# A change to a kernel

A Trainium2 kernel in raw Bass. Each change is traced through the code before it is run; then its result is given, and at the end why.

## The inputs

From the reference program:

~~~python
D_MODEL = 1024
BATCH = 1
SEQ = 256
DEPTH = 2
PLE_DIM = 256
EPS = 1e-6
N_ATTN_HEADS = 8
N_BUCKETS = 32
MAX_DISTANCE = 128
SC_WIDTH = D_MODEL // 2
CONV_WIDTH = 3
SWA_HEADS = N_ATTN_HEADS
SWA_KV_HEADS = 2
SWA_HEAD_DIM = (D_MODEL // 2) // SWA_HEADS
SWA_WINDOW = 128
SWA_BLOCK = 128
SWA_Q_WIDTH = SWA_HEADS * SWA_HEAD_DIM
SWA_KV_WIDTH = SWA_KV_HEADS * SWA_HEAD_DIM
D_IN_EVEN = 3 * SC_WIDTH + SWA_Q_WIDTH + 2 * SWA_KV_WIDTH
MOBA_HEADS = N_ATTN_HEADS
MOBA_HEAD_DIM = D_MODEL // MOBA_HEADS
MOBA_BLOCK = 256
MOBA_TOPK = 3
MOBA_Q_CHUNK = 32
D_FF = ((8 * D_MODEL // 3 + 127) // 128) * 128
N_EXPERTS = 8
TOP_K = 2
D_FF_EXPERT = 7 * D_MODEL // 2
N_EVEN = (DEPTH + 1) // 2
N_ODD = DEPTH // 2
kernel_name = "hybrid_conv_swa_moba_moe_trunk"
_drawn_inputs = setup_inputs
def setup_inputs(seed: int = 0) -> dict:
    key = jax.random.key(seed)
    ks = iter(jax.random.split(key, 40))
    f32 = jnp.float32
    def dense(shape, fan_in):
        return jax.random.normal(next(ks), shape, f32) * (fan_in ** -0.5)
    def gain(shape):
        return 1.0 + 0.05 * jax.random.normal(next(ks), shape, f32)
    return {
        "x": jax.random.normal(next(ks), (BATCH, SEQ, D_MODEL), f32),
        "p": jax.random.normal(next(ks), (DEPTH, BATCH, SEQ, PLE_DIM), f32),
        "rel_bias": 0.5 * jax.random.normal(next(ks), (N_BUCKETS, N_ATTN_HEADS), f32),
        "final_norm": gain((D_MODEL,)),
        "e_norm_mix": gain((N_EVEN, D_MODEL)),
        "e_w_in": dense((N_EVEN, D_MODEL, D_IN_EVEN), D_MODEL),
        "e_conv_w": dense((N_EVEN, CONV_WIDTH, SC_WIDTH), CONV_WIDTH),
        "e_sinks": 0.5 * jax.random.normal(next(ks), (N_EVEN, SWA_HEADS), f32),
        "e_w_out": dense((N_EVEN, SC_WIDTH + SWA_Q_WIDTH, D_MODEL), SC_WIDTH + SWA_Q_WIDTH),
        "e_norm_ffn": gain((N_EVEN, D_MODEL)),
        "e_ffn_gate": dense((N_EVEN, D_MODEL, D_FF), D_MODEL),
        "e_ffn_up": dense((N_EVEN, D_MODEL, D_FF), D_MODEL),
        "e_ffn_down": dense((N_EVEN, D_FF, D_MODEL), D_FF),
        "e_norm_ple": gain((N_EVEN, D_MODEL)),
        "e_ple_gate": dense((N_EVEN, D_MODEL, D_MODEL), D_MODEL),
        "e_ple_proj": dense((N_EVEN, PLE_DIM, D_MODEL), PLE_DIM),
        "o_norm_mix": gain((N_ODD, D_MODEL)),
        "o_w_qkv": dense((N_ODD, D_MODEL, 3 * D_MODEL), D_MODEL),
        "o_w_o": dense((N_ODD, D_MODEL, D_MODEL), D_MODEL),
        "o_norm_ffn": gain((N_ODD, D_MODEL)),
        "o_router": dense((N_ODD, D_MODEL, N_EXPERTS), D_MODEL),
        "o_exp_gate": dense((N_ODD, N_EXPERTS, D_MODEL, D_FF_EXPERT), D_MODEL),
        "o_exp_up": dense((N_ODD, N_EXPERTS, D_MODEL, D_FF_EXPERT), D_MODEL),
        "o_exp_down": dense((N_ODD, N_EXPERTS, D_FF_EXPERT, D_MODEL), D_FF_EXPERT),
        "o_norm_ple": gain((N_ODD, D_MODEL)),
        "o_ple_gate": dense((N_ODD, D_MODEL, D_MODEL), D_MODEL),
        "o_ple_proj": dense((N_ODD, PLE_DIM, D_MODEL), PLE_DIM),
    }
def setup_inputs(seed=0):
    import zlib
    import numpy as np
    out = dict(_drawn_inputs(seed))
    spreads = {}
    factors = {'e_sinks': 4.742, 'o_norm_ple': 66.872, 'e_norm_ple': 3.262, 'o_norm_mix': 2.96}
    for name, (base, spread) in spreads.items():
        noise = np.random.default_rng([zlib.crc32(name.encode()), seed]).standard_normal(out[name].shape)
        drawn = base * np.exp(spread * noise) if base else spread * noise
        out[name] = jnp.asarray(drawn.astype(out[name].dtype))
    for name, factor in factors.items():
        out[name] = (out[name] * factor).astype(out[name].dtype)
    return out
~~~

## The kernel

This version passes the check below. Parts that the changes do not touch are left out, as marked.

~~~python
from contextlib import ExitStack
import numpy as np
import concourse.bass as bass
from concourse import mybir
F32 = mybir.dt.float32
F32R = mybir.dt.float32r
I32 = mybir.dt.int32
ALU = mybir.AluOpType
ACT = mybir.ActivationFunctionType
AX = mybir.AxisListType.X
P = 128
SEQ, D, HEADS, BUCKETS, PLE = 256, 1024, 8, 32, 256
TT = SEQ // P
KC = D // P
EPS = 1e-6
HALF = 512
# ... lines 17 to 22 left out
PAIRS = D_FF // (2 * P)
EXPERTS, TOP_K, D_FFE = 8, 2, 3584
BLOCKS = D_FFE // HALF
EXTRA = 3
JOBS = EXPERTS + EXTRA
TILE = 2048
RAW, SPLIT = 6, 3
Q0_T, KV_T, CONV_T = 0, 2, 3
OUT0_T = 9
FFN_T = 13
PLE0_T = FFN_T + 3 * PAIRS
QK_T = PLE0_T + 5
V_T = QK_T + 8
OUT1_T = V_T + 4
PROJ1_T = OUT1_T + 4
MOE_T = PROJ1_T + 1
JOB_TILES = 6 * BLOCKS
# ... lines 40 to 65 left out
def trunk(nc, x, p, rel_bias, final_norm, e_norm_mix, e_w_in, e_conv_w, e_sinks, e_w_out,
# ... lines 67 to 72 left out
    with ExitStack() as ctx:
        def sb(name, shape, dt=F32):
            return ctx.enter_context(nc.sbuf_tensor(name, shape, dt))
        def sem(name):
            return ctx.enter_context(nc.semaphore(name))
# ... lines 78 to 81 left out
        xn = sb("xn", [P, TT, D])
# ... lines 83 to 92 left out
        gain = sb("gain", [P, 2, D])
# ... lines 94 to 98 left out
        ssq = sb("ssq", [P, 4, TT])
        rstd = sb("rstd", [P, TT])
# ... lines 101 to 136 left out
        bank = [ctx.enter_context(nc.psum_tensor(f"bank{i}", [P, HALF], F32)) for i in range(8)]
        tile_loaded = [sem(f"tile_loaded{i}") for i in range(RAW)]
        hi_made, lo_made, tile_used = sem("hi_made"), sem("lo_made"), sem("tile_used")
        x_loaded, cst_loaded = sem("x_loaded"), sem("cst_loaded")
        diag_in_loaded, aux_loaded = sem("diag_in_loaded"), sem("aux_loaded")
        first_gain_loaded = sem("first_gain_loaded")
        gain_loaded = [sem("gain_loaded0"), sem("gain_loaded1")]
        diag_ready, diag_copied = sem("diag_ready"), sem("diag_copied")
        diag_stored = [sem("diag_stored0"), sem("diag_stored1")]
        bias_loaded = [sem("bias_loaded0"), sem("bias_loaded1")]
        taps_ready, taps_made = sem("taps_ready"), sem("taps_made")
        pT_ready, p_hi_made, p_lo_made = sem("pT_ready"), sem("p_hi_made"), sem("p_lo_made")
        r_hi_made, r_lo_made = sem("r_hi_made"), sem("r_lo_made")
        memsets_done = sem("memsets_done")
        h_ready, squares_made, xn_ready = sem("h_ready"), sem("squares_made"), sem("xn_ready")
        xT_ready, x_hi_made, x_lo_made = sem("xT_ready"), sem("x_hi_made"), sem("x_lo_made")
        vec_step = sem("vec_step")
        q0_made, kv0_made, c_made, b_made = sem("q0_made"), sem("kv0_made"), sem("c_made"), sem("b_made")
        conv_hi_made, conv_lo_made, conv_made = sem("conv_hi_made"), sem("conv_lo_made"), sem("conv_made")
        qkv1_made = sem("qkv1_made")
        scores_ready, negmax_ready, exp_made = sem("scores_ready"), sem("negmax_ready"), sem("exp_made")
        probs_ready, probT_ready, probT_made = sem("probs_ready"), sem("probT_ready"), sem("probT_made")
        oT_ready, oT_hi_made, oT_lo_made = sem("oT_ready"), sem("oT_hi_made"), sem("oT_lo_made")
        silu_made, hid_made = sem("silu_made"), sem("hid_made")
        hid_hi_made, hid_lo_made = sem("hid_hi_made"), sem("hid_lo_made")
        gated_made = sem("gated_made")
        sig_made, proj_made = sem("sig_made"), sem("proj_made")
        logits_ready, route_exp_ready, route_exp_made = sem("logits_ready"), sem("route_exp_ready"), sem("route_exp_made")
        chosen_ready, ranks_ready, jobs_ready = sem("chosen_ready"), sem("ranks_ready"), sem("jobs_ready")
        pick_made, gather_ready, xg_hi_made, xg_lo_made = sem("pick_made"), sem("gather_ready"), sem("xg_hi_made"), sem("xg_lo_made")
        job_read = sem("job_read")
        pickT_ready, place_made = sem("pickT_ready"), sem("place_made")
        e_silu_made, e_hid_made = sem("e_silu_made"), sem("e_hid_made")
# ... lines 170 to 175 stand in the diff
            return eng.value_load(job_int[0:1, 3:4], min_val=EXPERTS, max_val=JOBS)
        def each_job(eng, body):
            with eng.Fori(0, EXPERTS) as j:
                body(j)
            n = job_count(eng)
            with eng.If(n > EXPERTS):
                with eng.Fori(EXPERTS, n) as j:
# ... lines 183 to 189 left out
            return [v[:, g] for g in range(SWA_KV)]
        def head_out(layer, hd, dst):
            if layer == 0:
# ... lines 193 to 201 stand in the diff
                if slot is not None or n >= RAW:
                    sp.wait_ge(lo_made, n - RAW + 1)
                slot = n % RAW if slot is None else slot
                sp.dma_start(raw[:, slot].rearrange("p (c n) -> p c n", c=src.shape[1]), src)\
                  .then_inc(tile_loaded[slot], 16)
            def cols_of(w, c0, n, k0=0, k=KC):
                return w[k0 * P:(k0 + k) * P, c0:c0 + n].rearrange("(c p) n -> p c n", p=P)
            def rows_of(w, pair):
                return w[pair * 2 * P:(pair + 1) * 2 * P, :].rearrange("(c p) n -> p c n", p=P)
            for t in range(TT):
                sp.dma_start(h[:, t], x[0, t * P:(t + 1) * P, :]).then_inc(x_loaded, 16)
# ... lines 213 to 244 left out
            def expert(j, e):
# ... lines 246 to 249 left out
                with sp.Fori(1, BLOCKS) as b:
                    for i, (w, k) in halves:
                        load(base + 6 * b + (i - 2), w[e, b, :, k:k + 4], slot=(MOE_T + 4 + i) % RAW)
                    for i in range(2):
                        load(base + 6 * b + (i + 2), ed[e, 2 * b + (i - 2)], slot=(MOE_T + 8 + i) % RAW)
                for i in range(2):
                    load(base + (JOB_TILES - 2 + i), ed[e, 2 * BLOCKS - 2 + i], slot=(MOE_T + 4 + i) % RAW)
            with sp.Fori(0, EXPERTS) as j:
                expert(j, j)
            nj = job_count(sp)
            with sp.If(nj > EXPERTS):
                with sp.Fori(EXPERTS, nj) as j:
                    expert(j, sp.value_load(job_int[0:1, bass.ds(j - EXPERTS, 1)], min_val=0, max_val=EXPERTS - 1))
# ... lines 263 to 269 stand in the diff
        def _(pool):
            def load_gain(i):
                pool.dma_start(gain[:, i % 2], bass.AP(tensor=gains[i].tensor, offset=gains[i].offset, ap=[[0, P], [1, D]]))\
# ... lines 273 to 286 left out
            def load_bias(layer):
                pool.wait_ge(diag_stored[layer], 16)
                for first, col, n in ((P, 0, P), (0, P, 2 * P)):
                    pool.dma_start(bias[:, :, col:col + n],
                                   bass.AP(tensor=diag_dram.tensor, offset=layer * HEADS * P * DIAGS + P - 1 + first,
                                           ap=[[DIAGS - 1, P], [P * DIAGS, HEADS], [1, n]])).then_inc(bias_loaded[layer], 16)
            store_diagonals(0)
            load_bias(0)
            store_diagonals(1)
# ... lines 296 to 302 stand in the diff
            act.dma_start(gain[:, 0], bass.AP(tensor=gains[0].tensor, offset=gains[0].offset, ap=[[0, P], [1, D]]))\
               .then_inc(first_gain_loaded, 16)
            act.dma_start(cst[:, :], consts).then_inc(cst_loaded, 16)
            def split(n, slot=None, rounds=None):
                slot = n % RAW if slot is None else slot
                rounds = n // RAW if rounds is None else rounds
                act.wait_ge(tile_loaded[slot], 16 * rounds + 16)
                act.activation(w_hi[:, slot % SPLIT], raw[:, slot], ACT.Copy).then_inc(hi_made, 1)
            def load_table(use, function):
                act.activation(table_probe[:, use:use + 1], cst[0:1, 0:1], function)
            def step(n, slot=None, rounds=None):
                act.wait_ge(tile_used, n + 1)
                split(n + SPLIT if slot is None else None, None if slot is None else (slot + SPLIT) % RAW, rounds)
# ... lines 316 to 322 stand in the diff
                for g, half, t, b in norm_groups(i):
                    act.wait_ge(xT_ready, 4 * i + g + 1)
                    act.activation(x_hi[:, 4 * half:4 * half + 4, t * P:(t + 1) * P],
                                   b[:, :].rearrange("p (c t) -> p c t", c=4), ACT.Copy).then_inc(x_hi_made, 1)
            def attention(layer, extra):
                first = layer * HEADS
                def exponentials(hd):
                    a = first + hd
                    s, st = score[:, a % 2], stat[:, a % 2]
                    act.wait_ge(negmax_ready, a + 1)
                    act.activation(s[:, 0:P], s[:, 0:P], ACT.Exp, bias=st[:, 1, 0:1], accum_out=st[:, 2, 0:1])
                    if layer == 0:
                        act.activation(st[:, 3, :], st[:, 1, :], ACT.Exp, bias=sink[:, hd:hd + 1])
                    act.activation(s[:, P:DIAGS], s[:, P:DIAGS], ACT.Exp, bias=st[:, 1, 1:2],
                                   accum_out=st[:, 2, 1:2]).then_inc(exp_made, 1)
                def output(hd):
                    act.wait_ge(oT_ready, first + hd + 1)
# ... lines 340 to 342 left out
                for hd in range(HEADS):
# ... lines 344 to 348 left out
                    act.wait_ge(probT_ready, first + hd + 1)
                    act.activation(probT[:, hd % 2], bank[6][:, 0:DIAGS], ACT.Copy).then_inc(probT_made, 1)
                output(HEADS - 1)
            def split_q():
                for n in range(2):
                    act.wait_ge(tile_loaded[n], 16)
                    for dst, src in zip(by_group(w_hi[:, n], True), by_group(raw[:, n], False)):
                        ins = act.activation(dst, src, ACT.Copy)
                    ins.then_inc(hi_made, 1)
# ... lines 358 to 407 left out
            ffn_up(FFN_T, 0, FFN_T % RAW, (rounds(FFN_T), rounds(FFN_T + 1)))
            ffn_hidden(0)
            with act.Fori(0, (PAIRS - 1) // 2) as r:
                for u in range(2):
                    n = FFN_T + 2 + 3 * u
# ... lines 413 to 427 stand in the diff
                step(QK_T + i)
                dst = (q1T if i < 4 else k1T)[:, 2 * (i % 4):2 * (i % 4) + 2]
                act.activation(dst, bank[i % 4][:, :].rearrange("p (j t) -> p j t", j=2), ACT.Copy).then_inc(qkv1_made, 1)
            def beside1(hd):
                i = hd
                if hd >= 4:
                    if hd != 6:
                        step(OUT1_T + (0, 1, None, 2)[hd - 4])
# ... lines 436 to 449 left out
            def gathered(j):
                act.wait_ge(gather_ready, j + 1)
                for half in range(2):
                    act.activation(x_hi[:, 4 * half:4 * half + 4, 0:P],
                                   bank[4 + half][:, :].rearrange("p (c t) -> p c t", c=4), ACT.Copy).then_inc(xg_hi_made, 1)
            def expert(j):
                done = JOB_TILES * j
                def st(k, b=None):
                    n = MOE_T + k
                    r = (n + SPLIT) // RAW + (JOB_TILES // RAW) * j
                    if b is None:
                        step(n + done, n % RAW, r)
                    else:
                        step(n + done + 6 * b, n % RAW, r + b)
                def silu_of():
                    act.activation(silu, bank[0][:, :], ACT.Silu).then_inc(e_silu_made, 1)
                def hidT_of(b):
                    act.wait_ge(hidT_ready, BLOCKS * j + b + 1)
                    act.activation(hidT_hi, bank[2][:, :].rearrange("p (c t) -> p c t", c=4), ACT.Copy).then_inc(hidT_hi_made, 1)
                st(0)
                st(1)
# ... lines 471 to 486 stand in the diff
                for half in range(2):
                    act.activation(y_sb[:, half * HALF:(half + 1) * HALF], bank[6 + half][:, :], ACT.Copy).then_inc(y_made, 1)
            gathered(0)
            nj = each_job(act, expert)
            load_table(4, ACT.Sigmoid)
# ... lines 492 to 499 stand in the diff
        def _(pe):
            def three(dst, stat_hl, mov_hl, start, stop, tick=None):
                for i, (a, b) in enumerate(PASSES):
                    mm = pe.matmul(dst, stat_hl[a], mov_hl[b], start=start and i == 0, stop=stop and i == 2)
                if tick is not None:
                    mm.then_inc(tick, 1)
            def w_tile(slot, n):
                return [w[:, slot % SPLIT].rearrange("p (c n) -> p c n", n=n) for w in (w_hi, w_lo)]
            def both(pair, *at):
                return [t[at] for t in pair]
            XHL, MHL = (x_hi, x_lo), (m_hi, m_lo)
# ... lines 511 to 521 stand in the diff
                w = w_tile(n, 2 * P)
                for t in range(TT):
                    for k in range(KC):
# ... lines 525 to 543 stand in the diff
                    mm.then_inc(xT_ready, 1)
            def attention(layer, qT_of, kT_of, v_of, extra):
                def scores(hd):
# ... lines 547 to 567 left out
                for hd in range(HEADS):
# ... lines 569 to 573 left out
                    for c in range(3):
                        mm = pe.transpose(bank[6][:, c * P:(c + 1) * P], score[:, a % 2, c * P:(c + 1) * P], ident)
                    mm.then_inc(probT_ready, 1)
# ... lines 577 to 579 left out
            pe.wait_ge(cst_loaded, 16)
            norm(0)
            pe.wait_ge(diag_in_loaded, 48)
# ... lines 583 to 589 stand in the diff
                for j in range(4):
                    for k in range(4):
                        three(bank[j][:, 0:SEQ], both(w, ALL, k, slice(j * P, (j + 1) * P)), both(XHL, ALL, 4 * i + k), (i, k) == (0, 0), (i, k) == (1, 3),
                              tile_used if (j, k) == (3, 3) else None)
# ... lines 594 to 596 left out
            for l in range(2):
                for c in range(2):
                    for t in range(TT):
                        mm = pe.transpose(bank[6 + l][:, c * SEQ + t * P:c * SEQ + (t + 1) * P],
                                          p_raw[:, l, t, c * P:(c + 1) * P], ident)
                mm.then_inc(pT_ready, 1)
# ... lines 603 to 605 left out
            for k in range(KC):
                three(bank[4][:, 0:SEQ], both(w, ALL, k, slice(0, P)), both(XHL, ALL, k), k == 0, k == KC - 1)
            token_tile(KV_T, 5, P, P, tile_used)
            pe.wait_ge(kv0_made, 2)
            pe.wait_ge(q0_made, 4)
            def group(hd):
                return slice(SWA_D * (hd // 4), SWA_D * (hd // 4) + SWA_D)
            def out_tile(i):
                if i == 0:
# ... lines 615 to 621 stand in the diff
                elif hd % 2:
                    out_tile(hd // 2 - 2)
            def conv_tile(hd):
# ... lines 625 to 628 left out
                up_tile(CONV_T + hd, hd % 4)
# ... lines 630 to 632 left out
            attention(0, lambda hd: q0T[group(hd), hd % 4], lambda hd: k0T[group(hd)],
                      lambda hd: [v0[:, t, group(hd)] for t in range(TT)], beside)
            out_tile(2)
# ... lines 636 to 661 stand in the diff
                    pe.wait_ge(silu_made, 2 * r + (1 + u))
                    up_tile(n + 6 * r, 0, n)
                    pe.wait_ge(hid_made, 2 * r + (1 + u))
                    up_tile(n + 1 + 6 * r, 1, n + 1)
                    pe.wait_ge(hid_lo_made, 2 * r + (1 + u))
                    acc_down(n + 2 + 6 * r, HHL, n + 2, False)
            pe.wait_ge(hid_lo_made, PAIRS)
# ... lines 669 to 691 stand in the diff
                    token_tile(V_T + hd, hd, 0, 2 * P, tile_used)
                elif hd != 6:
                    out_tile((0, 1, None, 2)[hd - 4])
# ... lines 695 to 697 left out
            norm(4)
            pe.wait_ge(x_lo_made, 20)
# ... lines 700 to 713 left out
            def gather(j):
                pe.wait_ge(pick_made, j + 1)
                for c in range(KC):
                    for t in range(TT):
                        mm = pe.matmul(bank[4 + c // 4][:, (c % 4) * P:(c % 4 + 1) * P], xn[:, t, c * P:(c + 1) * P],
                                       pick[:, t], start=t == 0, stop=t == TT - 1)
                mm.then_inc(gather_ready, 1)
            def scatter(j):
                pe.wait_ge(y_made, 2 * j + 2)
                pe.wait_ge(place_made, j + 1)
                for q in range(4):
                    pe.matmul(bank[2 + q][:, :], place[:, (q // 2) * P:(q // 2 + 1) * P],
                              y_sb[:, (q % 2) * HALF:(q % 2 + 1) * HALF], start=True, stop=True).then_inc(scatter_ready, 1)
# ... lines 727 to 732 stand in the diff
                        for kk in range(4):
                            three(bank[i // 2][:, :], both(XHL, ALL, 4 * (i % 2) + kk, slice(0, P)), both(w, ALL, kk),
                                  (i % 2, kk) == (0, 0), (i % 2, kk) == (1, 3), tile_used if kk == 3 else None)
                def down(k, b, prev, stop):
                    pe.wait_ge(hidT_lo_made, BLOCKS * j + prev + 1)
                    for i in range(2):
                        n = MOE_T + k + i
                        wait_tile(n + JOB_TILES * j if b is None else n + JOB_TILES * j + 6 * b)
                        w = w_tile(n, D)
                        for kk in range(2):
                            for half in range(2):
                                for q, (s, m) in enumerate(PASSES):
                                    mm = pe.matmul(bank[6 + half][:, :], (hidT_hi, hidT_lo)[s][:, 2 * i + kk, :],
                                                   w[m][:, kk, half * HALF:(half + 1) * HALF], start=False,
                                                   stop=stop and (i, kk, q) == (1, 1, 2), skip_group_check=True)
                        mm.then_inc(tile_used, 1)
                def turn(b):
                    pe.wait_ge(e_hid_made, BLOCKS * j + b + 1)
                    for c in range(4):
                        mm = pe.transpose(bank[2][:, c * P:(c + 1) * P], hid[:, c * P:(c + 1) * P], ident)
                    mm.then_inc(hidT_ready, 1)
                pe.wait_ge(xg_lo_made, 2 * j + 2)
                up(0)
                scatter(j)
                for half in range(2):
                    for q in range(4):
# ... lines 759 to 772 stand in the diff
            gather(0)
            pe.wait_ge(proj_made, 4)
            nj = each_job(pe, expert)
            pe.wait_ge(xg_lo_made, 2 * nj + 2)
            scatter(nj)
            gate(5, GATE1_T + JOB_TILES * nj, GATE1_T)
        @block.vector
        def _(ve):
            steps = [0]
            def link(ins):
                ins.then_inc(vec_step, 1)
                steps[0] += 1
                ve.wait_ge(vec_step, steps[0])
            def split(n, slot=None):
                slot = n % RAW if slot is None else slot % RAW
# ... lines 788 to 805 stand in the diff
                if between is not None:
                    between()
                for g, half, t, b in norm_groups(i):
                    ve.wait_ge(x_hi_made, 4 * i + g + 1)
# ... lines 810 to 818 stand in the diff
            def attention(layer, scale, extra):
                first = layer * HEADS
                def maxima(hd):
                    a = first + hd
# ... lines 823 to 827 left out
                    link(ve.scalar_tensor_tensor(out=s, in0=bank[4 + a % 2][:, 0:DIAGS], scalar=scale, in1=bias[:, hd],
# ... lines 829 to 834 left out
                    else:
                        ve.tensor_scalar(st[:, 1, :], st[:, 0, :], -1.0, None, ALU.mult).then_inc(negmax_ready, 1)
                def output(hd):
                    ve.wait_ge(oT_hi_made, first + hd + 1)
# ... lines 839 to 841 left out
                for hd in range(HEADS):
# ... lines 843 to 851 left out
                    ve.tensor_scalar(s[:, P:DIAGS], s[:, P:DIAGS], st[:, 4, 1:2], None, ALU.mult).then_inc(probs_ready, 1)
# ... lines 853 to 859 left out
            def split_q(n):
                ve.wait_ge(hi_made, n + 1)
                for dst, src, hi in zip(by_group(w_lo[:, n], True), by_group(raw[:, n], False), by_group(w_hi[:, n], True)):
                    ins = ve.tensor_tensor(dst, src, hi, ALU.subtract)
                ins.then_inc(lo_made, 1)
# ... lines 865 to 884 left out
            def conv_tile(hd):
                i, part = hd // 3, hd % 3
                ve.wait_ge(tile_used, CONV_T + hd + 1)
                ps = bank[hd % 4][:, :].rearrange("p (j t) -> p j t", j=2)
                if part == 1:
                    ve.wait_ge(c_made, i + 1)
                    link(ve.tensor_tensor(cu[:, 2 * i:2 * i + 2, 2:SEQ + 2], c_sb, ps, ALU.mult))
                    for tap in range(3):
                        for j in range(2):
                            src, w = cu[:, 2 * i + j, tap:tap + SEQ], conv_w[:, 4 * tap + 2 * i + j:4 * tap + 2 * i + j + 1]
                            if tap == 0:
                                ins = ve.tensor_scalar(conv_y[:, j], src, w, None, ALU.mult)
                            else:
                                ins = ve.scalar_tensor_tensor(out=conv_y[:, j], in0=src, scalar=w, in1=conv_y[:, j],
                                                              op0=ALU.mult, op1=ALU.add)
                        link(ins)
                if part == 2:
                    ve.tensor_tensor(conv_a, conv_y, ps, ALU.mult).then_inc(conv_made, 1)
                    ve.wait_ge(conv_hi_made, i + 1)
                    ve.tensor_tensor(m_lo[:, 2 * i:2 * i + 2], conv_a, m_hi[:, 2 * i:2 * i + 2], ALU.subtract)\
                        .then_inc(conv_lo_made, 1)
                split(CONV_T + hd + SPLIT)
            conv_tile(0)
# ... lines 908 to 915 stand in the diff
                ve.wait_ge(tile_used, n + 1)
                ve.wait_ge(silu_made, i + 1)
                if not isinstance(i, int):
                    ve.wait_ge(hid_lo_made, i)
                ve.tensor_tensor(hid, silu, bank[1][:, :], ALU.mult).then_inc(hid_made, 1)
# ... lines 921 to 923 left out
            split(FFN_T + SPLIT)
            hidden(FFN_T + 1, 0)
            split(FFN_T + 1 + SPLIT)
            hidden_lo(0)
            with ve.Fori(0, (PAIRS - 1) // 2) as r:
                for u in range(2):
                    n = FFN_T + 2 + 3 * u
                    i = 1 + u + 2 * r
                    split(n + SPLIT + 6 * r, n + SPLIT)
                    hidden(n + 1 + 6 * r, i)
# ... lines 934 to 941 stand in the diff
                        b = 2 * t + half
                        ve.wait_ge(sig_made, 4 * l + b + 1)
                        ve.tensor_tensor(sig[:, b], sig[:, b], proj(b), ALU.mult).then_inc(gated_made, 1)
                    for half in range(2):
                        b = 2 * t + half
                        ve.wait_ge(gated_made, 4 * l + b + 1)
                        at = h[:, t, half * HALF:(half + 1) * HALF]
                        ins = ve.tensor_tensor(at, at, sig[:, b], ALU.add)
                    ins.then_inc(h_ready, 1)
            norm(2)
            for i in range(-1, 4):
                split(PLE0_T + i + SPLIT)
            embed(0, lambda b: bank[b][:, :])
            norm(3)
            split(PLE0_T + 4 + SPLIT)
            for i in range(8):
                split(QK_T + i + SPLIT)
            def beside1(hd):
                if hd < 4:
                    split(V_T + hd + SPLIT)
# ... lines 962 to 969 stand in the diff
            R = lambda a, n: route[:, a:a + n]
            logit = R(0, 16).rearrange("p (t e) -> p t e", t=TT)
# ... lines 972 to 990 left out
            ve.tensor_scalar(negtop, top, -1.0, None, ALU.mult).then_inc(route_exp_ready, 1)
# ... lines 992 to 1014 left out
            def picks(j):
                ve.tensor_copy(job[:, :, :, :], jobs[:, bass.ds(j, 1), :, :]).then_inc(job_read, 1)
                ve.wait_ge(job_read, j + 1)
                for t in range(TT):
                    ve.tensor_scalar(pick_g[:, t], iota, job[:, 0, 0, t:t + 1], job[:, 0, 1, t:t + 1], ALU.is_equal, ALU.mult)
                for t in range(TT):
                    ins = ve.tensor_scalar(pick[:, t], iota, job[:, 0, 0, t:t + 1], None, ALU.is_equal)
                ins.then_inc(pick_made, 1)
            def gathered(j):
                for half in range(2):
                    ve.wait_ge(xg_hi_made, 2 * j + (half + 1))
# ... lines 1026 to 1033 stand in the diff
                    if not last:
                        ins.then_inc(scatter_added, 1)
                    elif q % 2:
                        ins.then_inc(h_ready, 1)
            def expert(j):
                def lo(k, b=None):
                    n = MOE_T + k + SPLIT
                    split(n + JOB_TILES * j if b is None else n + JOB_TILES * j + 6 * b, n)
                def hidden_of(k, b, looped):
                    n = MOE_T + k + 1 + JOB_TILES * j
                    ve.wait_ge(tile_used, n + 6 * b if looped else n)
                    ve.wait_ge(e_silu_made, BLOCKS * j + b + 1)
                    ve.tensor_tensor(hid, silu, bank[1][:, :], ALU.mult).then_inc(e_hid_made, 1)
                def hidT_of(b):
                    ve.wait_ge(hidT_hi_made, BLOCKS * j + b + 1)
                    ve.tensor_tensor(hidT_lo, bank[2][:, :].rearrange("p (c t) -> p c t", c=4), hidT_hi,
                                     ALU.subtract).then_inc(hidT_lo_made, 1)
# ... lines 1051 to 1068 stand in the diff
            picks(0)
            split(PROJ1_T + SPLIT)
            ve.memset(y_sb[:, 0:HALF], 0.0).then_inc(y_made, 1)
            ve.memset(y_sb[:, HALF:D], 0.0).then_inc(y_made, 1)
            ve.memset(place, 0.0).then_inc(place_made, 1)
            link(ve.tensor_tensor(tmp, before, over.unsqueeze(1).broadcast_to((P, E, E)), ALU.mult))
            ve.tensor_reduce(orank, tmp, AX, ALU.add)
            link(ve.tensor_reduce(eid[:, 3:4], over, AX, ALU.add))
            for o in range(EXTRA):
                ins = ve.scalar_tensor_tensor(out=is_o[:, o], in0=orank, scalar=float(o), in1=over, op0=ALU.is_equal, op1=ALU.mult)
            link(ins)
            link(ve.tensor_scalar(eid[:, 3:4], eid[:, 3:4], float(EXPERTS), None, ALU.add))
            link(ve.tensor_tensor(eid_terms, is_o, eidx.unsqueeze(1).broadcast_to((P, EXTRA, E)), ALU.mult))
            for q, of in enumerate((pos1, gate)):
                for t in range(TT):
                    ins = ve.tensor_tensor(terms[:, q, t], is_o, of[:, t].unsqueeze(1).broadcast_to((P, EXTRA, E)), ALU.mult)
            link(ins)
            ve.tensor_reduce(eid[:, 0:EXTRA], eid_terms, AX, ALU.add)
            link(ve.tensor_reduce(sums, terms, AX, ALU.add))
            ve.tensor_scalar(jobs[:, E:JOBS, 0].rearrange("p o t -> p t o"), sums[:, 0], -1.0 - P, None, ALU.add)
            ve.tensor_copy(jobs[:, E:JOBS, 1].rearrange("p o t -> p t o"), sums[:, 1])
            link(ve.memset(jobs[:, JOBS], -1.0))
# ... lines 1091 to 1097 stand in the diff
            norm(6)
_INS = ["x", "p", "rel_bias", "final_norm", "e_norm_mix", "e_w_in", "e_conv_w", "e_sinks", "e_w_out",
        "e_norm_ffn", "e_ffn_gate", "e_ffn_up", "e_ffn_down", "e_norm_ple", "e_ple_gate", "e_ple_proj",
# ... lines 1101 to 1114 left out
~~~

## The check

Each version is built for the chip and then run in the instruction-level simulator with its race detector on. The run must end, and the outputs must be finite and agree with the reference within bounds. A version can fail by a data race, a semaphore race, a deadlock, NaN or inf, wrong values, a read of memory that it has not written, or a refusal by the build. The simulator fills memory that was never written with NaN and refuses most reads of bytes that still belong to an earlier tile.

## Change 1, to the kernel above

~~~diff
--- before.py
+++ after.py
@@ -170,6 +170,7 @@
         hidT_ready, hidT_hi_made, hidT_lo_made = sem("hidT_ready"), sem("hidT_hi_made"), sem("hidT_lo_made")
         y_made, scatter_ready, scatter_added = sem("y_made"), sem("scatter_ready"), sem("scatter_added")
         out_stored = sem("out_stored")
+        sum_ready = sem("sum_ready")
         block = ctx.enter_context(nc.Block())
         def job_count(eng):
             eng.wait_ge(jobs_ready, 1)
@@ -193,9 +194,12 @@
                 lanes = slice(SWA_D * (hd % 2), SWA_D * (hd % 2) + SWA_D)
                 return dst[lanes, 4 + hd // 2, :], bank[7][lanes, 0:SEQ]
             return dst[:, hd, :], bank[7][:, 0:SEQ]
+        QUARTERS = [(half, t) for half in range(2) for t in range(TT)]
         def norm_groups(i):
             first = 0 if i in (0, 3) else 4
-            return [(g, g // 2, g % 2, bank[first + g]) for g in range(4)]
+            return [(g, half, t, bank[first + g]) for g, (half, t) in enumerate(QUARTERS)]
+        def wait_sum(eng, done, b, n):
+            eng.wait_ge(*((tile_used, n + 1) if b == 3 else (sum_ready, 3 * done + b + 1)))
         @block.sync
         def _(sp):
             def load(n, src, slot=None):
@@ -263,7 +267,7 @@
             for i in range(4):
                 load(JOB_TILES * nj + (GATE1_T + i), rows_of(o_ple_gate[0], i), slot=(GATE1_T + i) % RAW)
             for t in range(TT):
-                sp.wait_ge(xn_ready, TT * 6 + t + 1)
+                sp.wait_ge(xn_ready, 4 * 6 + 2 * t + 2)
                 sp.dma_start(out[0, t * P:(t + 1) * P, :], xn[:, t]).then_inc(out_stored, 16)
             sp.wait_ge(out_stored, 16 * TT)
         @block.gpsimd
@@ -296,7 +300,7 @@
             pool.wait_ge(negmax_ready, HEADS)
             load_bias(1)
             for i in range(2, 7):
-                pool.wait_ge(xn_ready, TT * (i - 1))
+                pool.wait_ge(xn_ready, 4 * (i - 1))
                 load_gain(i)
         @block.scalar
         def _(act):
@@ -316,7 +320,7 @@
             def norm(i, between):
                 for t in range(TT):
                     act.wait_ge(*((h_ready, TT * (i - 1) + t + 1) if i else (x_loaded, 32)))
-                    act.activation(xn[:, t], h[:, t], ACT.Square, accum_out=ssq[:, 0, t:t + 1]).then_inc(squares_made, 1)
+                    act.activation(xn[:, t], h[:, t], ACT.Square, scale=D ** -0.5, accum_out=ssq[:, 0, t:t + 1]).then_inc(squares_made, 1)
                 if i == 6:
                     return
                 between()
@@ -413,15 +417,15 @@
                     ffn_up(n + 6 * r, 1 + u + 2 * r, n % RAW, (rounds(n) + r, rounds(n + 1) + r))
                     step(n + 2 + 6 * r, (n + 2) % RAW, rounds(n + 2) + r)
                     ffn_hidden(1 + u + 2 * r)
-            def sigmoids():
+            def sigmoids(done, n):
                 for b in range(4):
+                    wait_sum(act, done, b, n)
                     act.activation(sig[:, b], bank[4 + b][:, :], ACT.Sigmoid).then_inc(sig_made, 1)
             norm(2, lambda: step(PLE0_T - 1))
             for i in range(4):
                 step(PLE0_T + i)
             load_table(1, ACT.Sigmoid)
-            act.wait_ge(tile_used, PLE0_T + 5)
-            sigmoids()
+            sigmoids(2, PLE0_T + 4)
             load_table(2, ACT.Exp)
             norm(3, lambda: split(PLE0_T + 4 + SPLIT))
             for i in range(8):
@@ -471,16 +475,16 @@
                 silu_of()
                 st(2)
                 st(3)
-                hidT_of(0)
                 act.wait_ge(pickT_ready, j + 1)
                 act.activation(place, bank[3][:, 0:2 * P], ACT.Copy).then_inc(place_made, 1)
                 with act.Fori(1, BLOCKS) as b:
                     st(-2, b)
                     st(-1, b)
                     silu_of()
+                    hidT_of(b - 1)
                     for k in range(4):
                         st(k, b)
-                    hidT_of(b)
+                hidT_of(BLOCKS - 1)
                 gathered(j + 1)
                 st(JOB_TILES - 2)
                 st(JOB_TILES - 1)
@@ -492,8 +496,7 @@
             norm(5, lambda: None)
             n = GATE1_T + JOB_TILES * nj
             step(n, GATE1_T % RAW, (GATE1_T + SPLIT) // RAW + (JOB_TILES // RAW) * nj)
-            act.wait_ge(tile_used, n + 4)
-            sigmoids()
+            sigmoids(4, n + 3)
             norm(6, None)
         PASSES = ((0, 1), (1, 0), (0, 0))
         @block.tensor
@@ -511,11 +514,15 @@
             ALL = slice(None)
             def wait_tile(n):
                 pe.wait_ge(lo_made, n + 1)
-            def up_tile(n, b, slot=None):
+            def wait_chunks(norm, k):
+                pe.wait_ge(x_lo_made, 4 * norm + 2 + 2 * (k // 4))
+            def up_tile(n, b, slot=None, norm=None):
                 wait_tile(n)
                 w = w_tile(n if slot is None else slot, 2 * P)
                 for f in range(2):
                     for k in range(KC):
+                        if norm is not None and f == 0 and k in (0, 4):
+                            wait_chunks(norm, k)
                         three(bank[b][:, f * SEQ:(f + 1) * SEQ], both(w, ALL, k, slice(f * P, (f + 1) * P)),
                               both(XHL, ALL, k), k == 0, k == KC - 1, tile_used if (f, k) == (1, KC - 1) else None)
             def token_tile(n, b, first, cols, tick):
@@ -525,19 +532,21 @@
                         three(bank[b][:, t * cols:(t + 1) * cols], both(XHL, ALL, k, slice(t * P, (t + 1) * P)),
                               both(w, ALL, k, slice(first, first + cols)), k == 0, k == KC - 1,
                               tick if (t, k) == (TT - 1, KC - 1) else None)
-            def down_tile(n, a, c0, b0, start, stop, slot=None):
+            def down_tile(n, a, c0, b0, start, stop, slot=None, last=False, norm=None):
                 wait_tile(n)
                 w = w_tile(n if slot is None else slot, D)
-                for kk in range(2):
-                    for t in range(TT):
-                        for half in range(2):
-                            three(bank[b0 + 2 * t + half][:, :], both(a, ALL, c0 + kk, slice(t * P, (t + 1) * P)),
-                                  both(w, ALL, kk, slice(half * HALF, (half + 1) * HALF)),
-                                  start and kk == 0, stop and kk == 1,
-                                  tile_used if (kk, t, half) == (1, TT - 1, 1) else None)
+                for b in range(4):
+                    t, half = b // 2, b % 2
+                    if norm is not None and b in (0, 2):
+                        wait_chunks(norm, 2 * b)
+                    for kk in range(2):
+                        three(bank[b0 + b][:, :], both(a, ALL, c0 + kk, slice(t * P, (t + 1) * P)),
+                              both(w, ALL, kk, slice(half * HALF, (half + 1) * HALF)),
+                              start and kk == 0, stop and kk == 1,
+                              None if kk == 0 else tile_used if b == 3 else sum_ready if last else None)
             def norm(i):
                 for g, half, t, b in norm_groups(i):
-                    pe.wait_ge(xn_ready, TT * i + t + 1)
+                    pe.wait_ge(xn_ready, 4 * i + g + 1)
                     for c in range(4):
                         at = (4 * half + c) * P
                         mm = pe.transpose(b[:, c * P:(c + 1) * P], xn[:, t, at:at + P], ident)
@@ -583,7 +592,7 @@
             for l in range(2):
                 pe.matmul(bank[4 + l][0:HEADS, 0:DIAGS], rel[:, :], oh[:, l * DIAGS:(l + 1) * DIAGS],
                           start=True, stop=True).then_inc(diag_ready, 1)
-            pe.wait_ge(x_lo_made, 4)
+            wait_chunks(0, 4)
             for i in range(2):
                 wait_tile(Q0_T + i)
                 w = w_tile(Q0_T + i, HALF)
@@ -615,7 +624,7 @@
                     pe.wait_ge(conv_lo_made, 2)
                 if i >= 2:
                     pe.wait_ge(oT_lo_made, 4 * i - 4)
-                down_tile(OUT0_T + i, MHL, 2 * i, 0, i == 0, i == 3)
+                down_tile(OUT0_T + i, MHL, 2 * i, 0, i == 0, i == 3, last=i == 3)
             def beside(hd):
                 if hd < 4:
                     conv_tile(hd + 2)
@@ -636,26 +645,27 @@
             out_tile(3)
             norm(1)
             HHL = (hid_hi, hid_lo)
-            pe.wait_ge(x_lo_made, 8)
-            up_tile(FFN_T, 0)
+            up_tile(FFN_T, 0, norm=1)
             up_tile(FFN_T + 1, 1)
-            pe.wait_ge(h_ready, TT)
             pe.wait_ge(memsets_done, 2)
             for b in range(4, 8):
                 for q in range(4):
                     pe.matmul(bank[b][:, q * P:(q + 1) * P], zeros_r[:, :], zeros_r[:, :], start=q == 0, stop=False,
                               skip_group_check=True)
-            def acc_down(n, a, slot, stop):
+            def acc_down(n, a, slot, last):
                 wait_tile(n)
                 w = w_tile(slot, D)
-                for kk in range(2):
-                    for t in range(TT):
-                        for half in range(2):
-                            for i, (s, m) in enumerate(PASSES):
-                                mm = pe.matmul(bank[4 + 2 * t + half][:, :], a[s][:, kk, t * P:(t + 1) * P],
-                                               w[m][:, kk, half * HALF:(half + 1) * HALF], start=False,
-                                               stop=stop and (kk, i) == (1, 2), skip_group_check=True)
-                mm.then_inc(tile_used, 1)
+                for b in range(4):
+                    t, half = b // 2, b % 2
+                    for kk in range(2):
+                        for i, (s, m) in enumerate(PASSES):
+                            mm = pe.matmul(bank[4 + b][:, :], a[s][:, kk, t * P:(t + 1) * P],
+                                           w[m][:, kk, half * HALF:(half + 1) * HALF], start=False,
+                                           stop=last and (kk, i) == (1, 2), skip_group_check=True)
+                    if b == 3:
+                        mm.then_inc(tile_used, 1)
+                    elif last:
+                        mm.then_inc(sum_ready, 1)
             with pe.Fori(0, (PAIRS - 1) // 2) as r:
                 for u in range(2):
                     n = FFN_T + 2 + 3 * u
@@ -669,23 +679,21 @@
             acc_down(PLE0_T - 1, HHL, PLE0_T - 1, True)
             def gate(i, n, at):
                 norm(i)
-                pe.wait_ge(x_lo_made, 4 * i + 4)
                 for g in range(4):
-                    down_tile(n + g, XHL, 2 * g, 4, g == 0, g == 3, at + g)
+                    down_tile(n + g, XHL, 2 * g, 4, g == 0, g == 3, at + g, last=g == 3, norm=None if g else i)
             down_tile(PLE0_T, (p_hi[:, 0], p_lo[:, 0]), 0, 0, True, True)
             gate(2, PLE0_T + 1, PLE0_T + 1)
             norm(3)
-            pe.wait_ge(x_lo_made, 16)
             for i in range(8):
                 if i >= 4:
                     pe.wait_ge(qkv1_made, i - 3)
-                up_tile(QK_T + i, i % 4)
+                up_tile(QK_T + i, i % 4, norm=None if i else 3)
             pe.wait_ge(qkv1_made, 8)
             def out_tile(i):
                 if i == 0:
                     pe.wait_ge(qkv1_made, 12)
                 pe.wait_ge(oT_lo_made, HEADS + 2 * i + 2)
-                down_tile(OUT1_T + i, MHL, 2 * i, 0, i == 0, i == 3)
+                down_tile(OUT1_T + i, MHL, 2 * i, 0, i == 0, i == 3, last=i == 3)
             def beside1(hd):
                 if hd < 4:
                     wait_tile(V_T + hd)
@@ -727,6 +735,8 @@
             def expert(j):
                 def up(k, b=None):
                     for i in range(4):
+                        if b is not None and i == 2:
+                            turn(b - 1)
                         n = MOE_T + k + i
                         wait_tile(n + JOB_TILES * j if b is None else n + JOB_TILES * j + 6 * b)
                         w = w_tile(n, HALF)
@@ -759,14 +769,13 @@
                         pe.matmul(bank[6 + half][:, q * P:(q + 1) * P], zeros_r[:, :], zeros_r[:, :], start=q == 0,
                                   stop=False, skip_group_check=True)
                 pe.wait_ge(scatter_added, 4 * j + 2)
-                turn(0)
                 for t in range(TT):
                     mm = pe.transpose(bank[3][:, t * P:(t + 1) * P], pick_g[:, t], ident)
                 mm.then_inc(pickT_ready, 1)
                 with pe.Fori(1, BLOCKS) as b:
                     up(-2, b)
                     down(2, b, b - 1, False)
-                    turn(b)
+                turn(BLOCKS - 1)
                 pe.wait_ge(scatter_added, 4 * j + 4)
                 gather(j + 1)
                 down(JOB_TILES - 2, None, BLOCKS - 1, True)
@@ -788,18 +797,23 @@
                 ve.wait_ge(hi_made, n + 1)
                 ve.tensor_tensor(w_lo[:, slot % SPLIT], raw[:, slot], w_hi[:, slot % SPLIT], ALU.subtract).then_inc(lo_made, 1)
             def norm(i, between=None):
-                v, a, b, y = ssq[:, 0], ssq[:, 1], ssq[:, 2], rstd[:, :]
-                ve.wait_ge(squares_made, TT * i + 2)
-                link(ve.tensor_scalar(v, v, 1.0 / D, EPS, ALU.mult, ALU.add))
-                link(ve.tensor_scalar(y.bitcast(I32), v.bitcast(I32), 1, None, ALU.logical_shift_right))
-                link(ve.tensor_scalar(y.bitcast(I32), y.bitcast(I32), -1.0, float(0x5F3759DF), ALU.mult, ALU.add))
+                v, half_v, b = ssq[:, 0], ssq[:, 1], ssq[:, 2]
+                T = [slice(t, t + 1) for t in range(TT)]
+                ve.wait_ge(squares_made, TT * (i + 1))
+                link(ve.tensor_scalar(v, v, EPS, None, ALU.add))
+                ve.tensor_scalar(half_v, v, -0.5, None, ALU.mult)
+                link(ve.tensor_scalar(rstd[:, :].bitcast(I32), v.bitcast(I32), -0.5, float(0x5F3759DF), ALU.mult, ALU.add))
                 for _ in range(3):
-                    link(ve.tensor_tensor(a, y, y, ALU.mult))
-                    link(ve.scalar_tensor_tensor(out=b, in0=a, scalar=-0.5, in1=v, op0=ALU.mult, op1=ALU.mult))
-                    link(ve.scalar_tensor_tensor(out=y, in0=b, scalar=1.5, in1=y, op0=ALU.add, op1=ALU.mult))
+                    for t in T:
+                        ins = ve.tensor_scalar(b[:, t], rstd[:, t], rstd[:, t], half_v[:, t], ALU.mult, ALU.mult)
+                    link(ins)
+                    for t in T:
+                        ins = ve.tensor_scalar(rstd[:, t], b[:, t], 1.5, rstd[:, t], ALU.add, ALU.mult)
+                    link(ins)
                 ve.wait_ge(*((gain_loaded[i % 2], 16 * ((i + 1) // 2)) if i else (first_gain_loaded, 16)))
-                for t in range(TT):
-                    ve.scalar_tensor_tensor(out=xn[:, t], in0=h[:, t], scalar=rstd[:, t:t + 1], in1=gain[:, i % 2],
+                for half, t in QUARTERS if i < 6 else [(half, t) for t in range(TT) for half in range(2)]:
+                    at = slice(half * HALF, (half + 1) * HALF)
+                    ve.scalar_tensor_tensor(out=xn[:, t, at], in0=h[:, t, at], scalar=rstd[:, t:t + 1], in1=gain[:, i % 2, at],
                                             op0=ALU.mult, op1=ALU.mult).then_inc(xn_ready, 1)
                 if i == 6:
                     return
@@ -810,9 +824,10 @@
                     at = (slice(None), slice(4 * half, 4 * half + 4), slice(t * P, (t + 1) * P))
                     ve.tensor_tensor(x_lo[at], b[:, :].rearrange("p (c t) -> p c t", c=4), x_hi[at],
                                      ALU.subtract).then_inc(x_lo_made, 1)
-            def add_banks(first):
+            def add_banks(first, done, n):
                 for t in range(TT):
                     for half in range(2):
+                        wait_sum(ve, done, 2 * t + half, n)
                         at = h[:, t, half * HALF:(half + 1) * HALF]
                         ins = ve.tensor_tensor(at, at, bank[first + 2 * t + half][:, :], ALU.add)
                     ins.then_inc(h_ready, 1)
@@ -908,8 +923,7 @@
             conv_tile(1)
             attention(0, SWA_D ** -0.5, beside)
             split(OUT0_T + 2 + SPLIT)
-            ve.wait_ge(tile_used, OUT0_T + 4)
-            add_banks(0)
+            add_banks(0, 0, OUT0_T + 3)
             norm(1)
             split(OUT0_T + 3 + SPLIT)
             def hidden(n, i):
@@ -934,8 +948,7 @@
                     split(n + 1 + SPLIT + 6 * r, n + 1 + SPLIT)
                     split(n + 2 + SPLIT + 6 * r, n + 2 + SPLIT)
                     hidden_lo(i)
-            ve.wait_ge(tile_used, PLE0_T)
-            add_banks(4)
+            add_banks(4, 1, PLE0_T - 1)
             def embed(l, proj):
                 for t in range(TT):
                     for half in range(2):
@@ -962,8 +975,7 @@
                 elif hd != 6:
                     split(OUT1_T + (0, 1, None, 2)[hd - 4] + SPLIT)
             attention(1, MOBA_D ** -0.5, beside1)
-            ve.wait_ge(tile_used, OUT1_T + 4)
-            add_banks(0)
+            add_banks(0, 3, OUT1_T + 3)
             norm(4)
             split(OUT1_T + 3 + SPLIT)
             E = EXPERTS
@@ -1026,8 +1038,8 @@
                     at = x_lo[:, 4 * half:4 * half + 4, 0:P]
                     ve.tensor_tensor(at, bank[4 + half][:, :].rearrange("p (c t) -> p c t", c=4),
                                      x_hi[:, 4 * half:4 * half + 4, 0:P], ALU.subtract).then_inc(xg_lo_made, 1)
-            def scattered(j, last=False):
-                for q in range(4):
+            def scattered(j, quarters, last=False):
+                for q in quarters:
                     ve.wait_ge(scatter_ready, 4 * j + (q + 1))
                     at = h[:, q // 2, (q % 2) * HALF:(q % 2 + 1) * HALF]
                     ins = ve.tensor_tensor(at, at, bank[2 + q][:, :], ALU.add)
@@ -1051,18 +1063,20 @@
                 for k in range(3):
                     lo(k)
                 hidden_of(3, 0, False)
+                scattered(j, range(2))
                 lo(3)
-                scattered(j)
-                hidT_of(0)
+                scattered(j, range(2, 4))
                 ve.wait_ge(place_made, j + 2)
                 picks(j + 1)
                 with ve.Fori(1, BLOCKS) as b:
-                    for k in range(-2, 1):
-                        lo(k, b)
+                    lo(-2, b)
+                    lo(-1, b)
+                    hidT_of(b - 1)
+                    lo(0, b)
                     hidden_of(1, b, True)
                     for k in range(1, 4):
                         lo(k, b)
-                    hidT_of(b)
+                hidT_of(BLOCKS - 1)
                 gathered(j + 1)
                 lo(JOB_TILES - 2)
                 lo(JOB_TILES - 1)
@@ -1091,7 +1105,7 @@
             ve.tensor_copy(job_int[:, :], eid[0:1, :]).then_inc(jobs_ready, 1)
             gathered(0)
             nj = each_job(ve, expert)
-            scattered(nj, last=True)
+            scattered(nj, range(4), last=True)
             norm(5)
             split(GATE1_T + SPLIT + JOB_TILES * nj, GATE1_T + SPLIT)
             embed(1, lambda b: proj1[:, b])
~~~

### Trace

1. The hunks, in order.
- New semaphore `sum_ready`. `QUARTERS` and `wait_sum` are added; `norm_groups` yields the same (half, t) pairs.
- The sync and pool waits on `xn_ready` are rescaled to 4 counts per norm.
- ACT: Square gains `scale=D ** -0.5`; `sigmoids` waits per bank; in the expert, `hidT_of` moves one trip later.
- PE: `wait_chunks`. `up_tile` and `down_tile` get a `norm` argument, and `down_tile` and `acc_down` run bank by bank with `last`. `norm` waits per quarter. The x_lo waits and `h_ready, TT` are dropped. `turn(b - 1)` moves inside `up`.
- DVE: new Newton code on `ssq`/`rstd`, xn in quarters, `add_banks` per bank, `scattered` split in two, `hidT_of` later.

2. Is the norm arithmetic right? The scale is 1/32, so the sum of squares is already the mean, and `v + EPS` matches the old v. `half_v` is -0.5v. The seed is the int bits times -0.5 plus 0x5F3759DF. The Trainium skill (DVE scalar operands) gives an fp32 ALU with fp32 immediates and int operands converted. Near 1.6e9 the spacing is 128, a relative error around 1e-5 in the seed, which three Newton trips absorb. Each trip computes b = y·y·half_v, then y = (b+1.5)·y, the same formula as before.

3. Operands and links there. `rstd[:, t]` with `t` a slice is [P,1], and both pointer scalars are F32. `half_v` has no link of its own, but the next instruction on the same queue is linked, and that wait precedes the first reader. The b writes are linked before y is written, and the y writes before the next read. `ssq[:, 0..2]` lie inside [P,4,TT] and are written before they are read. ACT overwrites `ssq[:, 0]` only after the later `h_ready`, which DVE gives after it has used it.

4. xn_ready counts. Four per norm: norms 0 to 5 give 24. The output waits 26 for t=0 and 28 for t=1; norm 6 uses t-outer order, so both halves of t are in. `load_gain(i)` waits 4(i-1), that is, norms 0..i-2 finished, and norm i-2 is the last reader of slot i%2. PE `norm` waits 4i+g+1, and QUARTERS order equals the group order, so group g's half and t are written.

5. sum_ready counts. The `last` sums are layer 0 out (done 0), FFN (1), gate 0 (2), layer 1 out (3), gate 1 (4). Each adds exactly three, for b=0,1,2 at kk=1, and b=3 ticks `tile_used`. `wait_sum` asks 3·done+b+1: for gate 1, 13, 14, 15. All increments come from PE in order. The Trainium skill (TensorE) says matmuls complete in program order, so a count names one bank. `tile_used` still moves once per tile. The b=3 waits are PLE0_T+5 in gate 0 and n+4 in gate 1, the removed constants.

6. Does anyone collide in PSUM while the last sum drains? DVE reads bank b0+b while PE writes b0+b+1: different banks. Afterwards PE goes to `norm`, which needs xn_ready, itself after every add. After FFN, PE goes to `down_tile(PLE0_T)` on banks 0..3 while DVE reads 4..7; bank 0 and 1 readers are finished by `pe.wait_ge(hid_lo_made, PAIRS)`. ACT's later split into w_hi after `sigmoids` follows its b=3 wait on `tile_used`.

7. Early chunk starts. x_lo_made 4i+2 means half 0, both t. For norm 1, `up_tile(FFN_T, 0, norm=1)` waits 6, reads k=0..3, then waits 8 at k=4. The zero matmuls into banks 4..7 follow that 8, so dropping the `h_ready` wait loses nothing: xn_ready already implies it. For norm 3 the transposes sit in banks 0..3; the tile writes bank 0 after 14, which covers groups 0 and 1, and banks 1..3 only after 16. For the gates, transposes are in banks 4..7 and so are the sums: b=0 and 1 overwrite banks 4 and 5 after 4i+2 (groups 0, 1 read), b=2 waits 4i+4 before banks 6, 7. Chunks 0 and 1 are in half 0. Gate 5 waits 22 and 24, reachable from six norms.

8. The expert loop: bank 0. The old `turn(b)` waited e_hid_made before the next `up`. Now `up(-2, b)` writes bank 0 at i=0 before turn(b-1)'s wait. Is silu(b-1) finished reading bank 0? For b=1, `pe.wait_ge(scatter_added, 4 * j + 2)` comes first, and DVE gives it after `hidden_of(3, 0, False)`, which waited e_silu_made. For b=2, i=0 needs lo_made of tile 10; DVE makes it with lo(1, 1), after `hidden_of(1, b, True)` of trip 1. For b=6 it is tile 34, lo(1, 5), likewise. The read is ordered.

9. Bank 1, hid, silu. Bank 1 is rewritten at i=2, after `turn(b - 1)` waited e_hid_made. DVE overwrites `hid` after tile_used reaches MOE_T+2+6b, and PE's turn stands before those tiles. ACT overwrites `silu` after tile 6b-1 is used; tile 6b-2 needed the lo that follows hidden(b-1) (or, for b=1, the scatter_added wait). Each closes.

10. Bank 2 and hidT. The first turn(0) writes bank 2 after scatter_added 4j+2, which covers q=0 and q=1, so bank 3 for the pick transposes is free too. turn(b) follows down's wait on hidT_lo_made for b-1. ACT rewrites hidT_hi after hidT_ready, which PE raises after the preceding down.

11. Could the new order deadlock? Trip b=1: PE takes tiles 4 and 5 (lo made before the loop), then turn(0). ACT: st(-2), st(-1) need tiles 4, 5 used, silu, then hidT_of(0) needs turn(0). DVE: lo of tiles 7, 8, hidT_of(0), then lo of tile 9, which ACT produces in st(0) after tile 6 is used. PE i=2 needs tile 6, made by lo(3) earlier; i=3 needs tile 7. down needs tile 8 and hidT_lo_made, both made before DVE's next blocking wait. Trips 2 to 6 repeat with +6. After the loop, turn(6), hidT_of(6), gather and the last down agree in order on the three engines.

12. Before the loop. DVE handles q=0,1, then lo(3), whose hi comes from ACT st(3), needing only tile 3 used; then q=2,3. `place_made, j + 2` needs pickT_ready, which needs just scatter_added 4j+2. Still four increments per job, so 4j+4 holds; gather(j+1) then writes banks 4, 5 after their reads. The final `scattered(nj, range(4), last=True)` keeps h_ready twice.

13. Weighing. No fault was found. The riskiest new access is PE's write to bank 0 at the start of `up(-2, b)`, closed by DVE's lo(1, b - 1) standing after `hidden_of(1, b - 1, True)` and, for b=1, by the scatter_added wait. Remaining doubt lies in omitted lines and in the mixed immediate and pointer scalars of the Newton step. The forecast is that the version passes.

Verdict before the run: it passes the check (chance of passing: 88 in 100).

### Result

The version passed the check.

## Why change 1 passed

A near version failed with a data race:

~~~text
PsumBankConflict: PSUM bank conflict (core 0): PE WRITE(bank2) and the earlier Activation READ(bank2) both use PSUM bank 2, partitions 0-31, and nothing orders them: the earlier instruction is Activation instruction #11 and engine PE is only synchronized with Activation instructions through #10.
Prior Instruction I-509 : ACT Activation wait:S[xT_ready]>=3 out=[dt.float32r@x_hi_set+1024:[[2048, 128], [256, 4], [1, 128]]] in=[dt.float32@bank2_set:[[512, 128], [1, 512]], 0, 1, 0] func=ActivationFunctionType.Copy  update:S[x_hi_made]++1
[cut]
~~~

From that version to this one:

~~~diff
--- before.py
+++ after.py
@@ -533,9 +533,11 @@
                               both(w, ALL, k, slice(first, first + cols)), k == 0, k == KC - 1,
                               tick if (t, k) == (TT - 1, KC - 1) else None)
-            def down_tile(n, a, c0, b0, start, stop, slot=None, last=False):
+            def down_tile(n, a, c0, b0, start, stop, slot=None, last=False, norm=None):
                 wait_tile(n)
                 w = w_tile(n if slot is None else slot, D)
                 for b in range(4):
                     t, half = b // 2, b % 2
+                    if norm is not None and b in (0, 2):
+                        wait_chunks(norm, 2 * b)
                     for kk in range(2):
                         three(bank[b0 + b][:, :], both(a, ALL, c0 + kk, slice(t * P, (t + 1) * P)),
@@ -591,6 +593,6 @@
                 pe.matmul(bank[4 + l][0:HEADS, 0:DIAGS], rel[:, :], oh[:, l * DIAGS:(l + 1) * DIAGS],
                           start=True, stop=True).then_inc(diag_ready, 1)
+            wait_chunks(0, 4)
             for i in range(2):
-                wait_chunks(0, 4 * i)
                 wait_tile(Q0_T + i)
                 w = w_tile(Q0_T + i, HALF)
@@ -679,7 +681,5 @@
                 norm(i)
                 for g in range(4):
-                    if g in (0, 2):
-                        wait_chunks(i, 2 * g)
-                    down_tile(n + g, XHL, 2 * g, 4, g == 0, g == 3, at + g, last=g == 3)
+                    down_tile(n + g, XHL, 2 * g, 4, g == 0, g == 3, at + g, last=g == 3, norm=None if g else i)
             down_tile(PLE0_T, (p_hi[:, 0], p_lo[:, 0]), 0, 0, True, True)
             gate(2, PLE0_T + 1, PLE0_T + 1)
~~~

The easiest place to break is PE reusing the norm's transpose banks before ACT and DVE have read them. Norm 0 puts groups 0 to 3 in banks 0 to 3, and the Q0 loop writes `bank[j][:, 0:SEQ]` for all four j on its first tile. `wait_chunks(0, 4)` before that loop waits `x_lo_made` at 4·0+2+2 = 4, so both readers of all four banks are done.

The near version had `wait_chunks(0, 4 * i)` inside the loop, which at i=0 waits only for 2, groups 0 and 1. Its message names ACT waiting `xT_ready` >= 3, reading bank 2 and writing `x_hi` at offset 1024, chunk 4: norm 0, group 2. The PE writer is not printed in full; likely it is the Q0 matmul at j=2. Half-0 chunks suffice as operands but do not free the banks.

The near `gate` had the same gap: after 4i+2 its first tile wrote banks 4 to 7 (not run). Now `if norm is not None and b in (0, 2)` waits 4i+2 before banks 4 and 5, and 4i+4 before banks 6 and 7.

The deciding rule comes from the message and from the PSUM page: two engines on one bank and quadrant must be ordered.

On a chip. No chip run of this version is shown, and a pass in the simulator leaves that open.

The trace in hindsight. The forecast was right. Step 7 decided it for norms 1 and 3 and the gates, but never traced norm 0, where the near version failed; step 13 ranked the expert loop's bank 0 higher.
Step 1, "the x_lo waits and `h_ready, TT` are dropped": only the `h_ready` wait is dropped; the x_lo waits shown as removed are replaced by `wait_chunks`, and for norm 0 the value stays 4.
Step 6, "DVE reads bank b0+b": for the two gates the reader is ACT in `sigmoids`.
Step 11, "down needs tile 8": `down(2, b, b - 1, False)` at b=1 takes tiles 8 and 9; tile 9 follows ACT's `st(0, b)`, needing only tile 6 used, so no cycle forms.
The pass settles, for the simulator, the Newton operands and the left-out lines step 13 left open.

To carry over. When one wait for a whole norm is split by operand chunk, list every PSUM bank the matmuls write after the first partial wait, and check that the readers of the transposes in each of those banks are covered, not only the chunks the matmuls read.
